# A change to a kernel

A Trainium2 kernel in raw Bass for eight cores. Each change is traced through the code before it is run; then its result is given, and at the end why.

## The inputs

From the reference program:

~~~python
D_MODEL = 2048
BATCH = 1
SEQ = 512
DEPTH = 1
CHUNK = 64
MIX_WIDTH = D_MODEL
HG_HEADS = 8
HG_HEAD_DIM = 128
HG_WIDTH = HG_HEADS * HG_HEAD_DIM
ATT_HEADS = 8
ATT_HEAD_DIM = 128
ATT_WIDTH = ATT_HEADS * ATT_HEAD_DIM
LEFT_CHUNKS = 8
BAND = (LEFT_CHUNKS + 1) * CHUNK
REL_CLIP = 128
D_FF = 5632
CONV_WIDTH = 3
PLE_DIM = 256
EPS = 1e-6
IN_SPLITS = (HG_WIDTH, HG_WIDTH, HG_WIDTH, HG_WIDTH, ATT_WIDTH, ATT_WIDTH, ATT_WIDTH)
IN_COLS = sum(IN_SPLITS)
kernel_name = "hybrid_hgrn2_chunkattn_convffn_ple"
_drawn_inputs = setup_inputs
def setup_inputs(seed: int = 0) -> dict:
    key = jax.random.key(seed)
    ks = jax.random.split(key, 20)
    f32 = jnp.float32
    nrm = lambda k, shape, s: jax.random.normal(k, shape, f32) * s
    return {
        "x": nrm(ks[0], (BATCH, SEQ, D_MODEL), 1.0),
        "p": nrm(ks[1], (DEPTH, BATCH, SEQ, PLE_DIM), 1.0),
        "norm_mix": 1.0 + nrm(ks[2], (DEPTH, D_MODEL), 0.02),
        "w_in": nrm(ks[3], (DEPTH, D_MODEL, IN_COLS), D_MODEL ** -0.5),
        "lb_logits": nrm(ks[4], (DEPTH + 1, HG_WIDTH), 0.5),
        "hg_norm": 1.0 + nrm(ks[5], (DEPTH, HG_HEAD_DIM), 0.02),
        "rel_bias": nrm(ks[6], (DEPTH, ATT_HEADS, 2 * REL_CLIP + 1), 0.5),
        "w_out": nrm(ks[7], (DEPTH, MIX_WIDTH, D_MODEL), MIX_WIDTH ** -0.5),
        "norm_ffn": 1.0 + nrm(ks[8], (DEPTH, D_MODEL), 0.02),
        "w_up": nrm(ks[9], (DEPTH, D_MODEL, 2 * D_FF), D_MODEL ** -0.5),
        "conv_w": nrm(ks[10], (DEPTH, CONV_WIDTH, 2 * D_FF), CONV_WIDTH ** -0.5),
        "conv_b": nrm(ks[11], (DEPTH, 2 * D_FF), 0.02),
        "w_down": nrm(ks[12], (DEPTH, D_FF, D_MODEL), D_FF ** -0.5),
        "norm_ple": 1.0 + nrm(ks[13], (DEPTH, D_MODEL), 0.02),
        "w_ple_gate": nrm(ks[14], (DEPTH, D_MODEL, D_MODEL), D_MODEL ** -0.5),
        "w_ple_proj": nrm(ks[15], (DEPTH, PLE_DIM, D_MODEL), PLE_DIM ** -0.5),
        "final_norm": 1.0 + nrm(ks[16], (D_MODEL,), 0.02),
    }
def setup_inputs(seed=0):
    import zlib
    import numpy as np
    out = dict(_drawn_inputs(seed))
    spreads = {}
    factors = {'norm_mix': 4.549,
     'hg_norm': 5.919,
     'norm_ffn': 12.469,
     'conv_b': 12.382,
     'norm_ple': 200.0,
     'final_norm': 24.528,
     'p': 8.0,
     'w_ple_gate': 8.0,
     'w_ple_proj': 8.0}
    for name, (base, spread) in spreads.items():
        noise = np.random.default_rng([zlib.crc32(name.encode()), seed]).standard_normal(out[name].shape)
        drawn = base * np.exp(spread * noise) if base else spread * noise
        out[name] = __import__('jax').numpy.asarray(drawn.astype(out[name].dtype))
    for name, factor in factors.items():
        out[name] = (out[name] * factor).astype(out[name].dtype)
    return out
~~~

## The kernel

This version passes the check below. Parts that the changes do not touch are left out, as marked.

~~~python
from contextlib import ExitStack
import concourse.bass as bass
from concourse import mybir
F32 = mybir.dt.float32
F32R = mybir.dt.float32r
U32 = mybir.dt.uint32
ALU = mybir.AluOpType
ACT = mybir.ActivationFunctionType
AX = mybir.AxisListType
CORES = 8
P = 128
S = 512
D = 2048
KT = D // P
HEADS = 8
OWN = S // CORES
HALO = 2
T = OWN + HALO
ST = S // P
HIST = S - P
Q0 = P - T
FFT = 5632 // P
PK = 2
EPS = 1e-6
LOWEST = -3.3895314e38
LEVELS = 8
GH = 4
# ... lines 28 to 34 stand in the diff
AHEAD = NHIGH - 1
DC = D // S
UC = FFT // 4
OWN_PARTS = [("AQ", 0), ("AQ", 1), ("OG", 0), ("OG", 1), ("RQ", 0), ("RQ", 1)]
OF = []
_own = [(_kind, _c, _k) for _kind, _c in OWN_PARTS for _k in range(8)]
OF += [("K", _h, _k) for _k in range(2) for _h in range(2)]
for (_kind, _h), _follow in zip([(_kind, _h) for _kind in "KF" for _h in range(HEADS)][2:],
                                [(0, 4), (4, 3)] + [(3, 2), (2, 3), (2, 2)] * 2 + [(3, 2), (4, 0)] + [(0, 0)] * 4):
    for _k in range(2):
        OF.append((_kind, _h, _k))
        OF += [_own.pop(0) for _ in range(_follow[_k])]
assert not _own
for _kind, _count, _halves in [
        ("V", 4, 8),
        ("O", DC, KT // 2),
        ("U", 2 * UC, KT // 2),
        ("D", DC, FFT // 2),
        ("G", DC, KT // 2)]:
    for _c in range(_count):
        OF += [(_kind, _c, _k) for _k in range(_halves)]
        if (_kind, _c) == ("D", 0):
            OF += [("E", _e, _k) for _e in range(DC) for _k in range(PK // 2)]
FIRST, LAST = {}, {}
for _n, (_kind, _c, _) in enumerate(OF):
    FIRST.setdefault((_kind, _c), _n)
    LAST[_kind, _c] = _n
HALVES = len(OF)
WHOLE = {("G", 0, 5), ("G", 1, 5), ("G", 2, 3), ("G", 2, 6), ("G", 3, 4), ("G", 3, 5)}
SPLIT_HALVES = [_n for _n in range(HALVES) if OF[_n] not in WHOLE]
SPLITS = {_n: _i for _i, _n in enumerate(SPLIT_HALVES)}
MIXER = FIRST["O", 0]
def step_after(n, us):
    left = us
    while left > 0:
        n += 1
        left -= 5.2 if OF[n][0] in "KFV" else 1.4
    return n
OWN_TURNS = [(kind, step_after(LAST[kind, c], 1.0), c) for kind, c in OWN_PARTS]
RQ_AT = OWN_PARTS.index(("RQ", 0))
AQ_T = [at for kind, at, _ in OWN_TURNS if kind == "AQ"]
SC_AT, PT_AT = [], []
KEYS_AT = []
for _h in range(HEADS):
    SC_AT.append(max([LAST["K", _h] + 2, AQ_T[_h // GH] + 1] + [x + 2 for x in SC_AT[-1:]]))
    KEYS_AT.append(max([LAST["K", _h] + 1] + [x + 1 for x in SC_AT[_h - 2:_h - 1] if _h >= 2]))
    PT_AT.append(max([step_after(SC_AT[-1], 3.5)] + [x + 1 for x in PT_AT[-1:]]))
LEVEL_AT = [LAST["F", 3] + 2, LAST["F", 7] + 2]
HIST_AT = [LEVEL_AT[0] + LEVELS + 1, LEVEL_AT[1] + LEVELS]
LB_AT = LAST["K", 0] + 10
REC_AT = [LAST["V", 0] + 2, LAST["V", 1] + 2]
ATT_AT = [LAST["V", 2] + 2, LAST["V", 3] + 2]
H_SQUARED = [LAST["O", DC - 1] + 4, LAST["D", DC - 1] + 1]
H_TURN = {}
for _r, _kind in enumerate("OD"):
    for _c in range(DC):
# ... lines 91 to 114 stand in the diff
    return ap.rearrange("p (b two m) -> p b two m", two=2, m=m)[:, :, 1, :]
def build(nc, xT, x_own, gains, w_all, lb_logits, hg_gain, bias_rows, halo_flag, conv, pT, masks, eye,
          gain_rows, outT):
    with ExitStack() as ctx:
        def sem(name):
            return ctx.enter_context(nc.semaphore(name))
        cursor = [(nc.sbuf_base + 63) // 64 * 64]
        def put(name, shape, dt=F32):
            size = 4
            for d in shape[1:]:
                size *= d
            off = cursor[0]
            cursor[0] += (size + 31) // 32 * 32
            return nc.alloc_sbuf_tensor_at(name, shape, dt, offset=off)
        ring, low_ring = [], []
        def put_unit(name):
            at = cursor[0]
            raw_unit = put(name, [P, UW])
            cursor[0] = at
            return raw_unit, put(f"{name}_lo", [P, UW], F32R)
        def add_unit(name):
# ... lines 136 to 141 stand in the diff
        tok_root = put("tok_root", [P, ST + 1])
        tok_rstd = put("tok_rstd", [P, ST + 1])
        gain = put("gain", [P, 4, KT])
        conv_c = put("conv_c", [P, 2 * FFT, 4])
        ones = put("ones", [P, P])
        ident = put("ident", [P, P])
        halo_first = put("halo_first", [P, T])
        lbl = put("lbl", [P, 2, HEADS])
        lb = put("lb", [P, 6, HEADS])
        hgn = put("hgn", [P, 1])
        flag = put("flag", [P, 1])
        eps = put("eps", [P, 1])
        neg_max = put("neg_max", [P, 2])
        row_sum = put("row_sum", [P, 2])
        row_inv = put("row_inv", [P, 2])
        ssq = put("ssq", [P, 3, DC])
        ss = put("ss", [P, 3])
        h_root = put("h_root", [P, 3])
        h_rstd = put("h_rstd", [P, 3])
        window_at = cursor[0]
        rstd = put("rstd", [P, S])
        mask = put("mask", [P, P + (LEVELS - 1) * P // 2])
        window_end, cursor[0] = cursor[0], window_at
        n_hi = put("n_hi", [P, KT, T], F32R)
        assert cursor[0] <= window_end
        cursor[0] = window_at
        gain_row = put("gain_row", [P, D // 2])
        assert cursor[0] <= window_end
        cursor[0] = window_end
        p_own = put("p_own", [P, PK, OWN])
        y_at = cursor[0]
        y = put("y", [P, KT, T])
        y_end, cursor[0] = cursor[0], y_at
        y_lo = put("y_lo", [P, KT, T], F32R)
        cursor[0] = y_at
        f_tmp = put("f_tmp", [P, 4, OWN])
        silu = put("silu", [P, 4, OWN])
        p_hi = put("p_hi", [P, PK, OWN], F32R)
        p_lo = put("p_lo", [P, PK, OWN], F32R)
        assert cursor[0] <= y_end
        cursor[0] = y_end
        score_at = cursor[0]
        sq = [put(f"sq{i}", [P, S]) for i in range(SQUARES)]
        sq_sum = put("sq_sum", [P, S])
        cursor[0] = score_at
        own_tok = [put(f"own_tok{i}", [P, S]) for i in range(2)]
        cursor[0] = score_at
# ... lines 189 to 194 left out
        cursor[0] = head_at
# ... lines 196 to 200 left out
        cursor[0] = score_at
# ... lines 202 to 204 left out
        tap = [[put(f"tap{half}_{i}", [P, 4, OWN]) for i in range(3)] for half in range(2)]
        cursor[0] = tap_at
        n_both = put("n_both", [P, KT, 2 * OWN], F32R)
        h_sq = put("h_sq", [P, S])
        assert cursor[0] <= score_at + 2 * 4 * UW
        cursor[0] = score_at
        spare = [put_unit(f"spare{i}") for i in range(4)]
        after_spare = cursor[0]
        cursor[0] = head_end
# ... lines 214 to 216 left out
        cursor[0] = bias_at
        qg = [put(f"qg{g}", [P, S]) for g in range(2)]
        kg = [put(f"kg{g}", [P, S]) for g in range(2)]
        fg = [put(f"fg{g}", [P, 1024]) for g in range(2)]
        assert cursor[0] <= bias_end and after_spare <= bias_end
        cursor[0] = bias_end
        xs_at = cursor[0]
        xs = put("xs", [P, KT, S])
        xs_end = cursor[0] + 128
        cursor[0] = xs_at
        iv = put("iv", [P, ST, S])
        gate = put("gate", [P, HEADS, T])
        prob_t = put("prob_t", [P, HEADS, ST, T])
        hist_at = cursor[0]
        k_hist = [put(f"k_hist{g}", [P, GH, HIST]) for g in range(2)]
        assert cursor[0] <= xs_end
        cursor[0] = xs_at
        aq = put("aq", [P, HEADS, T])
        cursor[0] = xs_end - 4 * UW
        spare.append(put_unit("spare4"))
        cursor[0] = xs_end - 4 * UW - 4 * KT * T
        assert cursor[0] >= hist_at
        y_hi = put("y_hi", [P, KT, T], F32R)
        cursor[0] -= 4 * KT * T + 4 * UW
        spare.append(put_unit("spare5"))
        cursor[0] = xs_end - 2 * 4 * UW - 4 * KT * T - 4 * S
        first_h_sq = put("first_h_sq", [P, S])
        cursor[0] = after_spare
        n_f = put("n_f", [P, KT, T])
        cursor[0] = after_spare
        n_lo = put("n_lo", [P, KT, T], F32R)
        h_at = cursor[0] = (cursor[0] + 63) // 64 * 64
        h = put("h", [P, D])
        rows_at = cursor[0]
        f_both = put("f_both", [P, FFT, 2 * OWN], F32R)
        assert cursor[0] <= xs_end
        cursor[0] = rows_at
        out_row = [put(f"out_row{c}", [P, S]) for c in range(DC - 1)]
        late_row = put("late_row", [P, D // 2])
# ... lines 256 to 267 stand in the diff
        cursor[0] = a_end
        assert cursor[0] <= nc.sbuf_usable_end, (cursor[0], nc.sbuf_usable_end)
        bank = [ctx.enter_context(nc.psum_tensor(f"bank{i}", [P, S], F32)) for i in range(8)]
        unit_in = [sem(f"unit_in{i}") for i in range(PLACES)]
        piece_in = [sem(f"piece_in{i}") for i in range(4)]
        first_in = [sem(f"first_in{i}") for i in range(2)]
        piece_hi = sem("piece_hi")
        piece_lo = sem("piece_lo")
        last_in_half = [sem(f"last_in_half{i}") for i in range(2)]
        x_in = [sem(f"x_in{i}") for i in range(8)]
        gain_in = sem("gain_in")
        const_in = sem("const_in")
        h_in = sem("h_in")
        row_in = sem("row_in")
        consts = sem("consts")
        nh_ready = sem("nh_ready")
        nl_ready = sem("nl_ready")
        sq_ready = sem("sq_ready")
        sq_added = sem("sq_added")
        ms_done = sem("ms_done")
        root_ready = sem("root_ready")
        rstd_ready = sem("rstd_ready")
        hi_ready = sem("hi_ready")
        lo_ready = sem("lo_ready")
        half_done = sem("half_done")
        tile_read = sem("tile_read")
        own_copied = sem("own_copied")
        own_turned = sem("own_turned")
        own_ready = sem("own_ready")
        dve_steps = sem("dve_steps")
        lb_step = sem("lb_step")
        lb_exp = sem("lb_exp")
        sc_done = sem("sc_done")
        sc_read = sem("sc_read")
        sc_max = sem("sc_max")
        sc_exp = sem("sc_exp")
        sc_prob = sem("sc_prob")
        pt_done = sem("pt_done")
        pt_copied = sem("pt_copied")
# ... lines 307 to 315 left out
        iv_act = sem("iv_act")
        iv_dve = sem("iv_dve")
        mix_done = sem("mix_done")
        hg_og = sem("hg_og")
        hg_sq = sem("hg_sq")
        hg_ms = sem("hg_ms")
        hg_root = sem("hg_root")
        y_ready = sem("y_ready")
        y_att = sem("y_att")
        yh_ready = sem("yh_ready")
        yl_ready = sem("yl_ready")
        h_ready = sem("h_ready")
        h_squared = sem("h_squared")
        h_summed = sem("h_summed")
        h_turned = sem("h_turned")
        h_factored = sem("h_factored")
        order_ready = sem("order_ready")
        h_sorted = sem("h_sorted")
        nf_ready = sem("nf_ready")
        n_high = sem("n_high")
        n_ready = sem("n_ready")
        u_copied = sem("u_copied")
        u_turned = sem("u_turned")
        taps_ready = sem("taps_ready")
        last_tap = sem("last_tap")
        pool_steps = sem("pool_steps")
        conv_ready = sem("conv_ready")
        silu_done = sem("silu_done")
        f_ready = sem("f_ready")
        fh_ready = sem("fh_ready")
        fl_ready = sem("fl_ready")
        ph_ready = sem("ph_ready")
        pl_ready = sem("pl_ready")
        gu_ready = sem("gu_ready")
        gate_summed = sem("gate_summed")
        gs_ready = sem("gs_ready")
        row_moved = sem("row_moved")
        row_applied = sem("row_applied")
# ... lines 354 to 371 stand in the diff
        def tile_bank(t):
            return bank[4 + t if t < 2 else t % 2]
        def row_gain(c):
            return (gain_row, late_row)[c // 2][0:OWN, c % 2 * S:c % 2 * S + S]
        block = ctx.enter_context(nc.Block())
        @block.sync
        def _(sp):
# ... lines 379 to 388 stand in the diff
                load_piece(1, part)
            load_x(2)
            load_x(3)
            load_half(2)
# ... lines 393 to 414 stand in the diff
                sp.dma_start(outT[:, cols], h[0:OWN, cols]).then_inc(stored, 16)
            sp.wait_ge(stored, 16 * DC)
        @block.gpsimd
        def _(pool):
            nc.gpsimd.memset(ones[:], 1.0)
            nc.gpsimd.memset(eps[:], EPS).then_inc(consts, 1)
            for j in range(2 * UC):
                c, half = divmod(j, 2)
                t0, t1, t2 = (tap[half][i][:] for i in range(3))
                pool.wait_ge(taps_ready, j + 1)
                nc.gpsimd.tensor_tensor(t1, t1, t0, ALU.add).then_inc(pool_steps, 1)
                pool.wait_ge(last_tap, j + 1)
                pool.wait_ge(pool_steps, j + 1)
                nc.gpsimd.tensor_tensor(t2, t2, t1, ALU.add).then_inc(conv_ready, 1)
                if half:
                    pool.wait_ge(conv_ready, j + 1)
                    pool.wait_ge(silu_done, c + 1)
                    if c:
                        pool.wait_ge(fl_ready, c)
                    nc.gpsimd.tensor_tensor(f_tmp[:], silu[:], t2, ALU.mult).then_inc(f_ready, 1)
                    pool.wait_ge(fh_ready, c + 1)
                    nc.gpsimd.tensor_tensor(f_both[:, 4 * c:4 * c + 4, OWN:], f_tmp[:],
                                            f_both[:, 4 * c:4 * c + 4, 0:OWN].bitcast(F32), ALU.subtract).then_inc(fl_ready, 1)
            pool.wait_ge(row_in, 16)
            pool.wait_ge(half_done, LAST["D", DC - 1] + 1)
            nc.gpsimd.tensor_copy(late_row[0:OWN, :], gain_row[OWN:2 * OWN, :]).then_inc(row_moved, 1)
            for c in range(DC - 1):
                cols = slice(S * c, S * c + S)
                if c == DC - 2:
                    pool.wait_ge(row_moved, 1)
                pool.wait_ge(h_ready, 2 * DC + c + 1)
                nc.gpsimd.tensor_tensor(out_row[c][0:OWN, :], h[0:OWN, cols], row_gain(c),
                                        ALU.mult).then_inc(row_applied, 1)
        @block.scalar
        def _(act):
            def high(n):
                act.wait_ge(*landed(n))
                if SPLITS[n] >= NHIGH:
                    act.wait_ge(half_done, SPLIT_HALVES[SPLITS[n] - NHIGH] + 1)
                nc.scalar.activation(high_part(n), raw(n), ACT.Copy).then_inc(hi_ready, 1)
            def high_piece(i, part):
                cols = slice(part * HW // 2, (part + 1) * HW // 2)
                act.wait_ge(piece_in[2 * part + i], 16)
                nc.scalar.activation(w_hi[i][:, cols], raw(i)[:, cols], ACT.Copy).then_inc((piece_hi, hi_ready)[part], 1)
# ... lines 459 to 462 left out
            def copy_own(i, kind, c):
                act.wait_ge(half_done, LAST[kind, c] + 1)
# ... lines 465 to 470 left out
            def take_own(i, kind, c):
# ... lines 472 to 475 left out
                elif kind == "RQ":
# ... lines 477 to 531 left out
            def root_h(r, tokens):
                act.wait_ge(h_summed, r + 1)
                nc.scalar.activation(h_root[0:tokens, r:r + 1], ss[0:tokens, r:r + 1], ACT.Sqrt, bias=eps[0:tokens, :],
                                     scale=1.0 / D).then_inc(root_ready, 1)
# ... lines 536 to 540 left out
            def copy_u(j):
                act.wait_ge(half_done, LAST["U", j] + 1)
# ... lines 543 to 548 left out
            def tap_last(j):
# ... lines 550 to 553 left out
                for k in range(4):
                    at = 4 * j + k
                    inst = nc.scalar.activation(tap[half][2][:, k, :], bank[2 + half][:, k * T + HALO:(k + 1) * T],
                                                ACT.Identity, bias=conv_c[:, at, 3:4], scale=conv_c[:, at, 2:3])
# ... lines 558 to 566 left out
            def upper_gate(c):
                act.wait_ge(half_done, LAST["G", c] + 1)
# ... lines 569 to 571 left out
            def sigmoid_gate(c):
# ... lines 573 to 578 left out
                else:
                    act.wait_ge(half_done, HALVES)
# ... lines 581 to 587 left out
            for m in range(KT):
                if m % 2 == 0:
                    act.wait_ge(x_in[m // 2], 16)
                nc.scalar.activation(a_hi[:, m, :], xs[:, m, :], ACT.Copy,
# ... lines 592 to 609 left out
            for m in range(12, KT):
# ... lines 611 to 621 left out
            nc.scalar.activation(root[:], bank[7][:], ACT.Sqrt, bias=eps[:], scale=1.0 / D)
            nc.scalar.activation(tok_root[:, 0:ST], bank[6][:, 0:2 * ST].rearrange("p (j two) -> p j two", two=2)[:, :, 0],
                                 ACT.Sqrt, bias=eps[:], scale=1.0 / D)
            nc.scalar.activation(tok_root[0:T, ST:ST + 1], bank[6][0:T, 2 * ST:2 * ST + 1],
                                 ACT.Sqrt, bias=eps[0:T, :], scale=1.0 / D).then_inc(root_ready, 1)
            for n in range(1, HALVES + 5):
                for c in range(4):
                    if n == LAST["V", c] + 1:
                        copy_values(c)
                for i, (kind, _, c) in enumerate(OWN_TURNS):
# ... lines 632 to 638 left out
                if 6 < n + AHEAD < HALVES and n > 1 and n + AHEAD in SPLITS:
# ... lines 640 to 643 left out
                for i, (kind, at, c) in enumerate(OWN_TURNS):
                    if n == at + 1:
# ... lines 646 to 668 left out
                if n == LAST["U", 2 * UC - 1] + 2:
                    act.wait_ge(half_done, LAST["U", 2 * UC - 1] + 1)
                    act.dma_start(gain_row[:], gain_rows).then_inc(row_in, 16)
                for c in range(DC):
                    if n == LAST["O", c] + 1:
                        square_h(0, c, T)
                    if n == LAST["D", c] + 1:
# ... lines 676 to 679 left out
                for j in range(2 * UC):
                    if n == LAST["U", j] + 1:
                        copy_u(j)
                    if n == LAST["U", j] + 7:
                        tap_last(j)
                    if j % 2 == 0 and n == LAST["U", j] + 11:
                        silu_gate(j // 2)
                    if j % 2 == 1 and n == LAST["U", j] + 12:
                        f_high(j // 2)
                if n == LAST["O", DC - 1] + 2:
                    act.wait_ge(half_done, LAST["O", DC - 1] + 1)
# ... lines 691 to 699 left out
            for c in range(2):
                cols = slice(S * c, S * c + S)
                act.wait_ge(h_factored, 3)
                act.wait_ge(row_applied, c + 1)
                nc.scalar.activation(h[0:OWN, cols], out_row[c][0:OWN, :], ACT.Copy,
                                     scale=h_rstd[0:OWN, 2:3]).then_inc(res_act, 1)
            for i, done in ((1, res_act), (3, res_dve)):
                cols = slice(S * i, S * i + S)
                act.wait_ge(done, 2)
                act.dma_start(outT[:, cols], h[0:OWN, cols]).then_inc(stored, 16)
        @block.vector
        def _(dve):
# ... lines 712 to 717 left out
            def low(n):
                dve.wait_ge(hi_ready, SPLITS[n] + 1)
                nc.vector.tensor_tensor(low_part(n), raw(n), high_part(n).bitcast(F32),
                                        ALU.subtract).then_inc(lo_ready, 1)
            def low_piece(i, part):
                cols = slice(part * HW // 2, (part + 1) * HW // 2)
                dve.wait_ge(*((piece_hi, i + 1) if part == 0 else (hi_ready, i + 1)))
                nc.vector.tensor_tensor(low_part(i)[:, cols], raw(i)[:, cols], w_hi[i][:, cols].bitcast(F32),
                                        ALU.subtract).then_inc((piece_lo, lo_ready)[part], 1)
            def window_low(m):
                dve.wait_ge(nh_ready, m + 1)
                nc.vector.scalar_tensor_tensor(a_lo[:, m, :], xs[:, m, :], gain[:, 0, m:m + 1],
                                               a_hi[:, m, :].bitcast(F32), ALU.mult, ALU.subtract).then_inc(nl_ready, 1)
# ... lines 731 to 747 left out
            def evac_tile(t, dst):
                dve.wait_ge(half_done, (LAST["K", t] if t < HEADS else LAST["F", t - HEADS]) + 1)
# ... lines 750 to 776 left out
            def decays(hd):
                g, at = hd // GH, hd % GH * P
# ... lines 779 to 781 left out
                nc.vector.tensor_scalar(fg[g][:, at:at + P], f_sig[:, HIST:S], rest, low_b, ALU.mult, ALU.add)
                nc.vector.tensor_scalar(kg[g][:, at:at + P], k_sig[:, HIST:S], rest, None, ALU.mult)
# ... lines 784 to 790 left out
            def halves(buf, m):
                return buf[:, 0:S].rearrange("p (b two m) -> p b two m", two=2, m=m)
            def level(g, lvl):
# ... lines 794 to 807 left out
                qv, kv = halves(q, m), halves(k, m)
# ... lines 809 to 821 left out
            def copy_values(c):
                if c:
                    dve.wait_ge(mix_done, c)
                for j in (1, 3):
                    dve.wait_ge(*((iv_done, (ST - 1) * c + j + 1) if j < ST - 1 else (half_done, LAST["V", c] + 1)))
# ... lines 827 to 842 left out
            def y_low(i):
                dve.wait_ge(yh_ready, i + 1)
                cols = slice(GH * i, GH * i + GH)
                nc.vector.tensor_tensor(y_lo[:, cols, :], y[:, cols, :], y_hi[:, cols, :].bitcast(F32),
                                        ALU.subtract).then_inc(yl_ready, 1)
            def add_out(c):
                if c == 0:
                    dve.wait_ge(h_in, 16)
                dve.wait_ge(half_done, LAST["O", c] + 1)
                cols = h[0:T, S * c:S * c + S]
                nc.vector.tensor_tensor(cols, cols, bank[c][0:T, :], ALU.add).then_inc(h_ready, 1)
            def add_down(c):
                dve.wait_ge(half_done, LAST["D", c] + 1)
                cols = h[0:OWN, S * c:S * c + S]
                step(nc.vector.tensor_tensor(cols, cols, bank[4 + c][0:OWN, :], ALU.add))
                settle()
                nc.vector.tensor_tensor(cols, cols, bank[4 + c][OWN:2 * OWN, :], ALU.add).then_inc(h_ready, 1)
# ... lines 860 to 907 left out
            def apply_gate(c):
                dve.wait_ge(gs_ready, c + 1)
                dve.wait_ge(half_done, LAST["E", c] + 1)
# ... lines 911 to 913 left out
                cols = h[0:OWN, S * c:S * c + S]
                nc.vector.tensor_tensor(cols, cols, sig, ALU.add).then_inc(h_ready, 1)
# ... lines 916 to 921 left out
            for m in range(KT):
# ... lines 923 to 938 left out
            for m in range(12, KT):
# ... lines 940 to 946 left out
            for n in range(1, HALVES + 5):
                for c in range(4):
                    if n == LAST["V", c] + 1:
                        copy_values(c)
                for c in range(DC):
                    if n == LAST["O", c] + 1:
                        add_out(c)
                    if n == LAST["D", c] + 1:
# ... lines 955 to 964 left out
                if n == LAST["D", DC - 1] + 1:
                    low(n + AHEAD - 1)
                if 6 < n + AHEAD < HALVES and n > 1 and n != LAST["D", DC - 1] and n + AHEAD in SPLITS:
# ... lines 968 to 994 left out
                for j in range(2 * UC):
                    if n == LAST["U", j] + 6:
# ... lines 997 to 1008 left out
            cols = slice(2 * S, 3 * S)
            dve.wait_ge(row_moved, 1)
            dve.wait_ge(row_applied, 3)
            nc.vector.tensor_scalar(h[0:OWN, cols], out_row[2][0:OWN, :], h_rstd[0:OWN, 2:3], None,
                                    ALU.mult).then_inc(res_dve, 1)
            cols = slice(3 * S, 4 * S)
            nc.vector.scalar_tensor_tensor(h[0:OWN, cols], h[0:OWN, cols], h_rstd[0:OWN, 2:3], row_gain(DC - 1),
                                           ALU.mult, ALU.mult).then_inc(res_dve, 1)
        @block.tensor
        def _(pe):
            def parts(n, kk, width):
                cols = slice(kk * width, (kk + 1) * width)
                return high_part(n)[:, cols], low_part(n)[:, cols]
            def window_tile(n, kind, i, k):
# ... lines 1023 to 1026 left out
                for kk in range(8):
                    kt = 8 * k + kk
                    hi, lo = parts(n, kk, P)
                    nc.tensor.matmul(out, hi, a_hi[:, kt, :], start=kt == 0, stop=False)
                    nc.tensor.matmul(out, hi, a_lo[:, kt, :], start=False, stop=False)
                    mm = nc.tensor.matmul(out, lo, a_hi[:, kt, :], start=False, stop=kt == KT - 1)
                return mm
            def first_tiles(k):
                for kk in range(8):
                    kt = 8 * k + kk
                    pe.wait_ge(nl_ready, kt + 1)
                    for i in range(2):
                        n = 2 * k + i
                        pe.wait_ge(*((piece_lo, i + 1) if kt < 4 else (lo_ready, n + 1)))
                        out = tile_bank(i)[:]
                        hi, lo = parts(n, kk, P)
                        nc.tensor.matmul(out, hi, a_hi[:, kt, :], start=kt == 0, stop=False)
                        nc.tensor.matmul(out, hi, a_lo[:, kt, :], start=False, stop=False)
                        mm = nc.tensor.matmul(out, lo, a_hi[:, kt, :], start=False, stop=kt == KT - 1)
                        if kk == 7:
                            mm.then_inc(half_done, 1)
            def window_values(n, c, k):
                for kk in range(2):
                    kt = 2 * k + kk
                    hi, lo = parts(n, kk, S)
                    for j in range(ST):
                        if kt == 0 and c == 0:
# ... lines 1054 to 1057 left out
                        if kt == 0 and c:
                            pe.wait_ge(iv_act if j % 2 == 0 else iv_dve, 2 * (c - 1) + j // 2 + 1)
                        x_hi, x_lo = a_hi[:, kt, j * P:(j + 1) * P], a_lo[:, kt, j * P:(j + 1) * P]
                        nc.tensor.matmul(bank[j][:], x_hi, hi, start=kt == 0, stop=False)
                        nc.tensor.matmul(bank[j][:], x_lo, hi, start=False, stop=False)
                        mm = nc.tensor.matmul(bank[j][:], x_hi, lo, start=False, stop=kt == KT - 1)
                        if kt == KT - 1 and j < ST - 1:
                            mm.then_inc(iv_done, 1)
                return mm
            def own_columns(n, k, out, x_hi, x_lo, t0, t1, tiles, ready=None):
                for kk in range(2):
                    kt = 2 * k + kk
                    if ready is not None:
                        pe.wait_ge(ready[0], ready[1] + kt // 4 + 1)
                    hi, lo = parts(n, kk, S)
                    nc.tensor.matmul(out, x_hi[:, kt, t0:t1], hi, start=kt == 0, stop=False)
                    nc.tensor.matmul(out, x_lo[:, kt, t0:t1], hi, start=False, stop=False)
                    mm = nc.tensor.matmul(out, x_hi[:, kt, t0:t1], lo, start=False, stop=kt == tiles - 1)
                return mm
            def paired_columns(n, k, out, both, tiles, ready):
                for kk in range(2):
                    kt = 2 * k + kk
                    if ready is not None:
                        pe.wait_ge(ready[0], ready[1] + kt // 4 + 1)
                    hi, lo = parts(n, kk, S)
                    if kt < tiles - 1:
                        nc.tensor.matmul(out[:], both[:, kt, :], hi, start=kt == 0, stop=False)
                    mm = nc.tensor.matmul(out[0:OWN, :], both[:, kt, 0:OWN], lo, start=False, stop=False)
                    if kt == tiles - 1:
                        mm = nc.tensor.matmul(out[:], both[:, kt, :], hi, start=False, stop=True)
                return mm
            def whole_columns(n, i, k):
                for kk in range(2):
                    kt = 2 * k + kk
                    mm = nc.tensor.matmul(bank[4 + i][0:OWN, :], n_f[:, kt, 0:OWN], raw(n)[:, kk * S:(kk + 1) * S],
                                          start=False, stop=kt == KT - 1)
                return mm
            def half_unit(n):
                kind, i, k = OF[n]
                if n in SPLITS:
                    pe.wait_ge(lo_ready, SPLITS[n] + 1)
                else:
                    pe.wait_ge(*landed(n))
                if kind in "KF":
                    mm = window_tile(n, kind, i, k)
                elif kind == "V":
                    mm = window_values(n, i, k)
                elif kind in ("AQ", "RQ", "OG"):
                    s = OWN_PARTS.index((kind, i))
                    if k == 0 and s >= 2:
                        pe.wait_ge(own_copied, s - 1)
                    mm = own_columns(n, k, bank[2 + s % 2][0:T, :], a_hi, a_lo, S - T, S, KT)
                elif kind == "O":
                    if k == 0:
                        pe.wait_ge(iv_dve if i % 2 else iv_act, 6 + i // 2 + 1)
                    mm = own_columns(n, k, bank[i][0:T, :], y_hi, y_lo, 0, T, KT, (yl_ready, 0) if i == 0 else None)
                elif kind == "U":
                    if k == 0:
                        pe.wait_ge(*((u_copied, i - 1) if i >= 2 else (h_ready, i + 1)))
                    mm = own_columns(n, k, bank[i % 2][0:T, :], n_hi, n_lo, 0, T, KT, (n_ready, 0) if i == 0 else None)
                elif kind == "D":
                    mm = paired_columns(n, k, bank[4 + i], f_both, FFT, (fl_ready, 0) if i == 0 else None)
                elif kind == "E":
# ... lines 1121 to 1124 left out
                else:
                    if n not in SPLITS:
                        mm = whole_columns(n, i, k)
                    elif i < DC - 1:
                        mm = paired_columns(n, k, bank[4 + i], n_both, KT, (n_ready, DC) if i == 0 else None)
                    else:
                        mm = own_columns(n, k, bank[4 + i][0:OWN, :], n_both[:, :, 0:OWN], n_both[:, :, OWN:], 0, OWN, KT)
                mm.then_inc(half_done, 1)
            def window_norm():
                pe.wait_ge(sq_added, KT - 1)
                pe.wait_ge(consts, 1)
                nc.tensor.matmul(bank[7][:], ones[:], sq_sum[:], start=True, stop=True)
                for j in range(ST + 1):
                    cols = slice(j * P, (j + 1) * P) if j < ST else slice(S - T, S)
                    mm = nc.tensor.matmul(bank[6][0:cols.stop - cols.start, 2 * j:2 * j + 2], sq_sum[:, cols],
# ... lines 1140 to 1162 left out
            def level(g, lvl):
# ... lines 1164 to 1173 left out
                for c in range(GH):
                    cols = slice(c * P, (c + 1) * P)
                    if lvl == 0:
                        mm = nc.tensor.matmul(dst[:, cols], kg[g][:, cols], qg[g][:, cols], start=True, stop=True)
                    else:
                        m = 2 ** (lvl - 1)
                        out = dst[:, c * P // 2:(c + 1) * P // 2].rearrange("p (b m) -> p b m", m=m)
                        mm = nc.tensor.matmul(out, kg[g][:, cols], odd_blocks(qg[g][:, cols], m), start=True, stop=True)
                mm.then_inc(lvl_done, 1)
            def history(g):
# ... lines 1184 to 1189 left out
                for i in range(GH):
                    for j in range(ST - 1):
                        at = (i % 2 * (ST - 1) + j) * T
                        mm = nc.tensor.matmul(bank[4 + i // 2][:, at:at + T], k_hist[g][:, i, j * P:(j + 1) * P],
# ... lines 1194 to 1224 left out
            def turn_h(r, c):
# ... lines 1226 to 1229 left out
                for k in range(4):
                    kt = 4 * c + k
                    mm = nc.tensor.transpose(bank[4 + c][:, k * tokens:(k + 1) * tokens],
                                             h[0:tokens, kt * P:(kt + 1) * P], ident[0:tokens, 0:tokens])
# ... lines 1234 to 1248 left out
            for n in range(4, HALVES):
# ... lines 1250 to 1256 left out
                for i, (_, at, _) in enumerate(OWN_TURNS):
                    if n == at:
# ... lines 1259 to 1269 left out
                    if n == REC_AT[g]:
                        mix_recurrence(g)
                    if n == REC_AT[g] + 1:
                        sum_o(g)
                    if n == ATT_AT[g]:
                        mix_attention(g)
                for j in range(2 * UC):
                    if n == LAST["U", j] + 4:
                        turn_u(j)
def kernel(x, p, norm_mix, w_in, lb_logits, hg_norm, rel_bias, w_out, norm_ffn,
           w_up, conv_w, conv_b, w_down, norm_ple, w_ple_gate, w_ple_proj, final_norm):
    import numpy as np
    import concourse.bacc as bacc
    from concourse.bass_utils import run_bass_kernel_spmd as run
    f32 = [np.asarray(a) for a in (x, p, norm_mix, w_in, lb_logits, hg_norm, rel_bias, w_out, norm_ffn,
                                   w_up, conv_w, conv_b, w_down, norm_ple, w_ple_gate, w_ple_proj, final_norm)]
    (x, p, norm_mix, w_in, lb_logits, hg_norm, rel_bias, w_out, norm_ffn,
     w_up, conv_w, conv_b, w_down, norm_ple, w_ple_gate, w_ple_proj, final_norm) = f32
    c = np.ascontiguousarray
    WIDTH = HEADS * P
    def tiles(part, hd):
        at = part * WIDTH + hd * P
        return w_in[0][:, at:at + P].reshape(KT, P, P).transpose(1, 0, 2).reshape(P, 2, HW).transpose(1, 0, 2)
    def chunk(w, c):
        return w[:, S * c:S * c + S].reshape(-1, 2, P, S).transpose(0, 2, 1, 3).reshape(-1, P, HW)
    PARTS = {"RQ": 0, "F": 1, "I": 2, "OG": 3, "AQ": 4, "K": 5, "AV": 6}
    halves = []
    segment = {}
    for kind, i, k in OF:
        if k == 0:
            if kind in "KF":
                segment[kind, i] = tiles(PARTS[kind], i)
            elif kind == "V":
                segment[kind, i] = chunk(w_in[0], PARTS["I" if i < 2 else "AV"] * 2 + i % 2)
            elif kind in PARTS:
                segment[kind, i] = chunk(w_in[0], PARTS[kind] * 2 + i)
            elif kind == "U":
                segment[kind, i] = chunk(w_up[0], i % 2 * UC + i // 2)
# ... lines 1308 to 1314 stand in the diff
    lbt = lb_logits.reshape(2, HEADS, P).transpose(2, 0, 1)
    s, t = np.arange(P)[:, None], np.arange(P)[None, :]
    lv = [s == t] + [(s // (2 * m) == t // (2 * m)) & (s // m % 2 == 0) & (t // m % 2 == 1)
                     for m in (1, 2, 4, 8, 16, 32, 64)]
    lv = [lv[0]] + [b.reshape(P, -1, 2, m)[:, :, 1].reshape(P, P // 2)
                    for b, m in zip(lv[1:], (1, 2, 4, 8, 16, 32, 64))]
    masks = np.concatenate(lv, axis=1).astype(np.float32)
    window = np.concatenate([np.arange(HIST)[::-1], np.arange(HIST, S)])
    own_pos = np.arange(S - T, S)
    clip = (rel_bias.shape[2] - 1) // 2
    rel_or_none = np.concatenate([rel_bias[0], np.full((HEADS, 1), LOWEST, np.float32)], axis=1)
    shared = {
        "in_gains": gains, "in_weights": stream, "in_lb": lbt, "in_hgn": hg_norm.reshape(P, 1),
        "in_conv": cv, "in_masks": masks, "in_eye": np.eye(P, dtype=np.float32),
        "in_gain_rows": np.repeat(final_norm.reshape(2, D // 2), OWN, axis=0),
    }
    shared = {n: c(a) for n, a in shared.items()}
    padded = np.concatenate([np.zeros((S, D), np.float32), x[0]], axis=0)
    maps = []
    for core in range(CORES):
        first = OWN * (core + 1) - S
        xw = padded[first + S:first + 2 * S]
        same_or_before = own_pos[:, None] // OWN >= window[None, :] // OWN
        seen = same_or_before & (window[None, :] + first >= 0)
        rel = np.clip(own_pos[:, None] - window[None, :], -clip, clip) + clip
        rel = np.where(seen, rel, 2 * clip + 1)
        own = {
            "in_x": xw[window].reshape(S, KT, P).transpose(2, 1, 0),
            "in_x_own": np.concatenate([xw[own_pos[HALO:]], xw[own_pos[:HALO]]], axis=0),
            "in_bias": rel_or_none[:, rel].transpose(1, 0, 2),
            "in_flag": np.where(np.arange(P)[:, None] >= HALO, 1.0, float(core > 0)).astype(np.float32),
            "in_p": p[0, 0, OWN * core:OWN * (core + 1)].reshape(OWN, PK, P).transpose(2, 1, 0),
        }
        maps.append({**shared, **{n: c(a) for n, a in own.items()}})
    names = ["in_x", "in_x_own", "in_gains", "in_weights", "in_lb", "in_hgn", "in_bias", "in_flag", "in_conv",
             "in_p", "in_masks", "in_eye", "in_gain_rows"]
    nc = bacc.Bacc("TRN2", target_bir_lowering=False, num_devices=1, dynamic_dma_scratch_size=1024)
    args = [nc.dram_tensor(n, maps[0][n].shape, mybir.dt.from_np(maps[0][n].dtype), kind="ExternalInput").ap()
            for n in names]
    out = nc.dram_tensor("out_t", (OWN, D), F32, kind="ExternalOutput").ap()
    build(nc, *args, out)
    r = run(nc, maps, core_ids=list(range(CORES)))
    return c(np.concatenate([r.results[core]["out_t"] for core in range(CORES)], axis=0).reshape(1, S, D))
~~~

## The check

Each version is built for the chip and then run in the instruction-level simulator with its race detector on. The run must end, and the outputs must be finite and agree with the reference within bounds. A version can fail by a data race, a semaphore race, a deadlock, NaN or inf, wrong values, a read of memory that it has not written, or a refusal by the build. The simulator fills memory that was never written with NaN and refuses most reads of bytes that still belong to an earlier tile.

## Change 1, to the kernel above

~~~diff
--- before.py
+++ after.py
@@ -28,7 +28,7 @@
 SQUARES = 6
 EARLY_SQ = {4: 0, 6: 1, 8: 2, 10: 3, 12: 4}
 RING = 7
-QUARTERS = 8
+PAIRS = KT // 2
 UW = 2048
 HW = UW // 2
 NHIGH = 6
@@ -91,24 +91,41 @@
         H_TURN[LAST[_kind, _c] + (3 if _c < DC - 1 else 2)] = (_r, _c)
 assert KEYS_AT == sorted(KEYS_AT) and KEYS_AT[-1] <= LAST["F", 0]
 assert LEVEL_AT[0] + LEVELS <= LEVEL_AT[1] and LEVEL_AT[1] + LEVELS <= REC_AT[0]
-FIRST_FREE = [0] * RING + [FIRST["V", 3] + 2 * (_i // 2) + 2 for _i in range(QUARTERS)]
+FIRST_FREE = [0] * RING + [OF.index(("V", 3, _k)) + 1 for _k in range(PAIRS)]
 FIRST_FREE += [REC_AT[1] + 3] * 2 + [HIST_AT[1] + 2] * 3 + [LAST["V", 3] + 4]
-LAST_HELD = [HALVES] * (RING + QUARTERS) + [LAST["U", 0]] * 2 + [HALVES] * 2 + [LAST["U", 14], LAST["U", 2]]
+LAST_HELD = [HALVES] * (RING + PAIRS) + [LAST["U", 0]] * 2 + [HALVES] * 2 + [LAST["U", 14], LAST["U", 2]]
 PLACES = len(FIRST_FREE)
+TWINS = [_i for _i in range(0, RING - 1, 2)] + [RING + _i for _i in range(0, PAIRS, 2)] + [RING + PAIRS, RING + PAIRS + 2]
+ALONE = [_i for _i in range(PLACES) if _i not in TWINS and _i - 1 not in TWINS]
+TWIN_PART = (FIRST["U", 1] // 2, LAST["D", 2] // 2)
 def place_units():
-    free_after, held = list(FIRST_FREE), [None] * PLACES
-    slot_of, load_of, before = [], [], []
+    free_after, used = list(FIRST_FREE), [False] * PLACES
+    slot_of, transfer_of, transfers = [], [], []
     count = [0] * PLACES
-    for u in range(HALVES // 2):
-        i = min((at, i) for i, at in enumerate(free_after) if LAST_HELD[i] > 2 * u)[1]
-        assert free_after[i] < 2 * u or u < RING
-        slot_of.append(i)
-        before.append(held[i])
-        count[i] += 1
-        load_of.append(count[i])
-        held[i] = u
-        free_after[i] = 2 * u + 2
-    return slot_of, load_of, before
+    u = 0
+    while u < HALVES // 2:
+        choices = [(free_after[i], 1, i) for i in range(PLACES) if LAST_HELD[i] > 2 * u]
+        if TWIN_PART[0] <= u < TWIN_PART[1]:
+            choices = [(at, k, i) for at, k, i in choices if i in ALONE]
+            choices += [(max(free_after[i:i + 2]), 2, i) for i in TWINS if min(LAST_HELD[i:i + 2]) > 2 * u + 2]
+        at, units, i = min(choices)
+        assert at < 2 * u or u < RING
+        if u >= 2:
+            count[i] += 1
+        transfers.append((u, units, i, count[i], at if all(used[i:i + units]) else None))
+        for k in range(units):
+            slot_of.append(i + k)
+            transfer_of.append(len(transfers) - 1)
+            used[i + k] = True
+            free_after[i + k] = 2 * (u + k) + 2
+        u += units
+    return slot_of, transfer_of, transfers
+class Rows:
+    def __init__(self, pairs):
+        self.pairs = pairs
+    def __getitem__(self, at):
+        rows, kt, cols = at
+        return self.pairs[kt // 2][rows, kt % 2, cols]
 def level_offset(m):
     return 1024 - 1024 // m
 def odd_blocks(ap, m):
@@ -136,6 +153,7 @@
             raw_unit, low_unit = put_unit(name)
             ring.append(raw_unit)
             low_ring.append(low_unit)
+        ring_at = cursor[0]
         for i in range(RING):
             add_unit(f"ring{i}")
         w_hi = [put(f"w_hi{i}", [P, HW], F32R) for i in range(NHIGH)]
@@ -256,12 +274,26 @@
         assert cursor[0] <= xs_end
         cursor[0] = xs_end
         a_at = cursor[0]
-        a_hi = put("a_hi", [P, KT, S], F32R)
-        a_lo = put("a_lo", [P, KT, S], F32R)
+        hi_pairs, lo_pairs = [], []
+        for i in range(PAIRS):
+            pair_at = cursor[0]
+            hi_pairs.append(put(f"a_hi{i}", [P, 2, S], F32R))
+            lo_pairs.append(put(f"a_lo{i}", [P, 2, S], F32R))
+            pair_end, cursor[0] = cursor[0], pair_at
+            add_unit(f"ring{RING + i}")
+            assert cursor[0] == pair_end
+        a_hi, a_lo = Rows(hi_pairs), Rows(lo_pairs)
         a_end = cursor[0]
-        for i in range(QUARTERS):
-            cursor[0] = a_at + i % 2 * (a_end - a_at) // 2 + i // 2 * 4 * UW
-            add_unit(f"ring{RING + i}")
+        spare_at = [score_at + i * 4 * UW for i in range(4)]
+        twin_at = {i: ring_at + i * 4 * UW for i in TWINS if i < RING}
+        twin_at.update({RING + i: a_at + i * 4 * UW for i in range(0, PAIRS, 2)})
+        twin_at.update({RING + PAIRS + i: spare_at[i] for i in (0, 2)})
+        after_pairs = cursor[0]
+        twin = {}
+        for i, at in twin_at.items():
+            cursor[0] = at
+            twin[i] = put(f"twin{i}", [P, 2 * UW])
+        cursor[0] = after_pairs
         for raw_unit, low_unit in spare:
             ring.append(raw_unit)
             low_ring.append(low_unit)
@@ -354,18 +386,25 @@
         res_act = sem("res_act")
         res_dve = sem("res_dve")
         stored = sem("stored")
-        slot_of, load_of, before = place_units()
+        slot_of, transfer_of, transfers = place_units()
         def landed(n):
             if 2 <= n < 4:
                 return first_in[n - 2], 16
             if n >= HALVES - 2:
                 return last_in_half[n - HALVES + 2], 16
-            return unit_in[slot_of[n // 2]], 16 * (load_of[n // 2] - (slot_of[n // 2] < 2))
+            _, _, i, count, _ = transfers[transfer_of[n // 2]]
+            return unit_in[i], 16 * count
         def raw(n):
             at = n % 2 * HW
-            return ring[slot_of[n // 2]][:, at:at + HW]
+            u, units, i, _, _ = transfers[transfer_of[n // 2]]
+            if units == 2:
+                return twin[i][:, (n // 2 - u) * UW + at:(n // 2 - u) * UW + at + HW]
+            return ring[i][:, at:at + HW]
         def high_part(n):
             return w_hi[SPLITS[n] % NHIGH][:]
+        def from_stream(u, units):
+            size = P * UW
+            return w_all[u * size:(u + units) * size].rearrange("(p c) -> p c", p=P)
         def low_part(n):
             at = n % 2 * HW
             return low_ring[slot_of[n // 2]][:, at:at + HW]
@@ -379,10 +418,10 @@
             def load_x(i):
                 sp.dma_start(xs[:, 2 * i:2 * i + 2, :], xT[:, 2 * i:2 * i + 2, :]).then_inc(x_in[i], 16)
             def load_half(n):
-                sp.dma_start(raw(n), w_all[n // 2][:, n % 2 * HW:n % 2 * HW + HW]).then_inc(landed(n)[0], 16)
+                sp.dma_start(raw(n), from_stream(n // 2, 1)[:, n % 2 * HW:n % 2 * HW + HW]).then_inc(landed(n)[0], 16)
             def load_piece(i, part):
                 cols = slice(i * HW + part * HW // 2, i * HW + (part + 1) * HW // 2)
-                sp.dma_start(ring[0][:, cols], w_all[0][:, cols]).then_inc(piece_in[2 * part + i], 16)
+                sp.dma_start(ring[0][:, cols], from_stream(0, 1)[:, cols]).then_inc(piece_in[2 * part + i], 16)
             for part in range(2):
                 load_x(part)
                 load_piece(0, part)
@@ -393,22 +432,22 @@
             load_half(3)
             for i in range(4, 8):
                 load_x(i)
-            for u in range(2, HALVES // 2):
-                if before[u] is not None:
-                    sp.wait_ge(half_done, 2 * before[u] + 2)
-                elif slot_of[u] == PLACES - 1:
+            for u, units, i, count, free_after in transfers[2:]:
+                if free_after is not None:
+                    sp.wait_ge(half_done, free_after)
+                elif i == PLACES - 1:
                     sp.wait_ge(y_att, 2)
-                elif slot_of[u] >= RING + QUARTERS + 2:
+                elif i >= RING + PAIRS + 2:
                     sp.wait_ge(hist_done, 2)
-                elif slot_of[u] >= RING + QUARTERS:
+                elif i >= RING + PAIRS:
                     sp.wait_ge(y_ready, 2)
-                elif slot_of[u] >= RING:
-                    sp.wait_ge(half_done, FIRST["V", 3] + 2 * ((slot_of[u] - RING) // 2) + 2)
+                elif i >= RING:
+                    sp.wait_ge(half_done, FIRST_FREE[i])
                 if u == HALVES // 2 - 1:
                     load_half(2 * u)
                     load_half(2 * u + 1)
                 else:
-                    sp.dma_start(ring[slot_of[u]][:], w_all[u]).then_inc(unit_in[slot_of[u]], 16)
+                    sp.dma_start((twin[i] if units == 2 else ring[i])[:], from_stream(u, units)).then_inc(unit_in[i], 16)
             for i, done in ((2, res_dve), (0, res_act)):
                 cols = slice(S * i, S * i + S)
                 sp.wait_ge(done, 1)
@@ -1308,7 +1347,8 @@
             else:
                 segment[kind, i] = chunk({"O": w_out, "D": w_down, "E": w_ple_proj, "G": w_ple_gate}[kind][0], i)
         halves.append(segment[kind, i][k:k + 1])
-    stream = np.concatenate(halves, axis=0).reshape(HALVES // 2, 2, P, HW).transpose(0, 2, 1, 3).reshape(-1, P, UW)
+    units = np.concatenate(halves, axis=0).reshape(HALVES // 2, 2, P, HW).transpose(0, 2, 1, 3).reshape(-1, P, UW)
+    stream = np.concatenate([units[u:u + k].transpose(1, 0, 2).ravel() for u, k, _, _, _ in place_units()[2]])
     up_order = np.array([4 * c + half * FFT + k for c in range(UC) for half in range(2) for k in range(4)])
     cv = np.concatenate([conv_w[0], conv_b], axis=0).reshape(4, 2 * FFT, P)[:, up_order].transpose(2, 1, 0)
     gains = np.concatenate([norm_mix, norm_ffn, norm_ple, final_norm[None]], axis=0).reshape(4, KT, P).transpose(2, 0, 1)
~~~

### Trace

1. The hunks in order.
- Constants: `QUARTERS` goes and `PAIRS = KT // 2` = 8 arrives, the same number.
- Placement: `FIRST_FREE` and `LAST_HELD` get per-pair entries. `TWINS`, `ALONE` and `TWIN_PART` are new. `place_units` returns transfers of one or two units, and `Rows` wraps the split a_hi/a_lo.
- `ring_at` is recorded.
- SBUF: a_hi and a_lo become eight pairs each, interleaved. Ring slot RING+i lies on pair i, and `twin` tensors alias two neighbouring slots.
- `landed` and `raw` are rewritten, and `from_stream` is new.
- SP loads and their waits on half_done, y_att, hist_done and y_ready are rewritten.
- Host: the stream becomes 1-D, and twin transfers are stored row-interleaved.

2. Space and overlay. A pair is 2*512*4 = 4096 B of hi plus 4096 B of lo, 8192 B in all. A unit is UW*4 = 8192 B. `assert cursor[0] == pair_end` therefore holds, and a_end stays at a_at + 65536, so nothing grows.

`add_unit` appends slots 7..14 in order. The later loop appends the spares as 15..20, so `ring[i]` matches the indices of `FIRST_FREE` (7+8+2+3+1 = 21).

3. Do the twin tensors cover the right two slots? TWINS = 0, 2, 4, 7, 9, 11, 13, 15, 17, and ALONE = 6, 19, 20. Ring units are put one after the other from ring_at, so slot 2 is at ring_at + 2*8192. Slots 7.. follow from a_at. spare0..3 are put from score_at straight after `cursor[0] = score_at`.

In `raw`, the second unit of a twin reads column UW + at. `low_part` uses `low_ring[i+1]`, which starts 8192 B later: the same bytes. The in-place subtraction keeps exactly equal input and output addresses. The cursor is restored from `after_pairs`.

4. Does `Rows` serve every printed use? Among these are `a_hi[:, m, :]`, `a_lo[:, m, :]`, `a_hi[:, kt, :]`, `a_lo[:, kt, :]`, `x_hi[:, kt, t0:t1]` and `a_hi[:, kt, j * P:(j + 1) * P]`. All use a three-part index with an integer in the middle, and `kt // 2`, `kt % 2` reach the right row. `.bitcast` is applied to the returned slice. Innermost runs stay contiguous and the partition dim stays 128. Some lines that may use a_hi are left out; they are not judged.

5. Is a pair still being read when its slot is first loaded? `FIRST_FREE[7+k]` is OF.index(("V",3,k))+1. V3 half k reads kt = 2k and 2k+1, exactly pair k, in hi and lo. Every K, F and own half comes before V in OF.

SP waits with `sp.wait_ge(half_done, FIRST_FREE[i])`, and the half's last matmul increments half_done. The skill page on TensorE says matmuls complete in program order, so all reads of that pair are over. This closes.

6. Numbers for the schedule. K/F take 32 halves and own 48, so V is 80..111, O 112..143, U 144..319, D0 320..341, E 342..345, D1 346..367, D2 368..389, D3 390..411 and G 412..443. HALVES = 444, or 222 units. TWIN_PART = (152//2, 389//2) = (76, 194).

Ring trips: u=7 takes slot 0 with free 2, and SP waits half_done ≥ 2, which is correct. HIST_AT[1]+2 is about 91, so u=52, 53, 54 take 17, 18, 19 (first use, waiting `hist_done`). 15 and 16 are free at 100 and go to u=60 and 61. Slots 7..14 become free at 105..112 and are all taken between about u=64 and u=75.

7. Could a twin contain one used and one unused slot, so that `all(used[...])` is false and only a first-use wait is issued? By the walk, at u=76 only slot 20 is unused, and it is ALONE. It goes to u=76 and waits `sp.wait_ge(y_att, 2)` as the old branch did for PLACES-1. The twin (15,16) is barred, since LAST_HELD = 151 is not above 154. Every other twin has both slots used, so its wait is max(free_after).

8. Twin trips. At u=77, slots (4,5) held u=56 and 57, so the wait is half_done ≥ 116; units 77 and 78 are written. At u=79 slot 6 is single (118). At u=80, (0,1) has maximum 126. A middle trip, u=95: (4,5) is free at 2*78+2 = 158, against 2u = 190. Both slots' raw readers (ACT high, DVE low) precede the PE half through hi_ready and lo_ready, so half_done covers them.

Could the wait deadlock against the lookahead of 5 halves on ACT and DVE? The slack is about 30 halves in the twin part and 12 in the early ring, beyond that lookahead. Every transfer needs only halves before at < 2u, as the assert states. No cycle appears.

9. Held limits. Slot 19 stays single and obeys 2u < LAST U14 = 263. Slot 20 obeys 167 and therefore serves only u=76. Twins test `min(LAST_HELD[i:i + 2]) > 2 * u + 2`, which is right for the second unit. n_both is asserted within score_at + 2*4*UW, so it misses spares 2 and 3, used by twin 17.

10. Semaphores. A twin increments `unit_in[i]` by 16 once, and both units' `landed` name that i and count through transfer_of. Singles in slot i+1 use `unit_in[i+1]`. Units 0 and 1 do not count because of `if u >= 2`, matching the separate piece_in and first_in. Could two loads share one semaphore in flight? A new load on i waits until the former unit in i has been consumed, which comes after its full landing. The DMA page's warning about a shared in-flight semaphore is therefore met. The last unit, u=221, is single because 221 ≥ 194, and it uses last_in_half.

11. Stream layout. `units[u:u + k].transpose(1, 0, 2).ravel()` is P by k*UW, row-major. `from_stream` takes elements u*P*UW to (u+k)*P*UW and views them "(p c) -> p c", so the columns agree with the twin. Offsets hold because each transfer occupies k*P*UW elements. load_half and load_piece address units 0, 1 and 221, all single. The destination is 128 partitions of 16 KiB contiguous runs, far below the 65,535-descriptor limit of the DMA page.

12. Dropped names: `before`, `load_of` and `QUARTERS` appear in no printed line of the new version. `place_units()[2]` in `kernel` unpacks five fields, as they were appended.

13. Weighing. No fault was found. The riskiest new access is the 2 MiB twin DMA over two slots whose old units ended at different times; it is closed by `max(free_after[i:i + 2])` feeding `sp.wait_ge(half_done, free_after)`. What remains is any uses of a_hi in left-out lines and the builder's handling of a 1-D DRAM tensor. The forecast is a pass.

Verdict before the run: it passes the check (chance of passing: 90 in 100).

### Result

The version passed the check. It also gave the right result on a Trainium2 chip.

## Why change 1 passed

A near version read memory that it had not written, or went out of bounds:

~~~text
RuntimeError: Attempt to read data for sbuf tensor ring4_57 (id: 14) accessed memory that's potentially conflicting with
  - twin4_199 (line 145, 
~~~

From that version to this one:

~~~diff
--- before.py
+++ after.py
@@ -397,5 +397,8 @@
         def raw(n):
             at = n % 2 * HW
-            return ring[slot_of[n // 2]][:, at:at + HW]
+            u, units, i, _, _ = transfers[transfer_of[n // 2]]
+            if units == 2:
+                return twin[i][:, (n // 2 - u) * UW + at:(n // 2 - u) * UW + at + HW]
+            return ring[i][:, at:at + HW]
         def high_part(n):
             return w_hi[SPLITS[n] % NHIGH][:]
~~~

The riskiest place is a twin transfer's second life. One DMA writes `twin4`, whose bytes also belong to `ring4` and `ring5`, and ACT and DVE then read them through `raw(n)`. The rule that decides, from the near version's message, is that the simulator refuses most reads through one tensor name of bytes whose latest writer used another.

`if units == 2:` returns `twin[i]` at column `(n // 2 - u) * UW + at`; otherwise `ring[i]` is returned. Readers and DMA therefore share one name. The near version always returned `ring[slot_of[n // 2]]`; its run stopped reading `ring4_57`, in conflict with `twin4_199`. That fits the placement: the first twin is u=77, on slots 4 and 5. The addresses were equal in both versions, so only the name differed. Whether the chip would have minded is not run for that version; the same addresses suggest not.

The other risks close too. `max(free_after[i:i + 2])` makes the DMA wait until both slots are consumed (116 for u=77), `FIRST_FREE` of 105 to 112 frees each a_hi/a_lo pair after its last V matmul, and the host ravels each pair in the layout `from_stream` reads.

The trace in hindsight. The forecast was right. Step 3 decided it, with steps 5 to 8: it quotes the twin column in `raw`, and recounting gives the same slots, halves and waits (76, 194, 116, 126, 158). Step 3 closed the matter by addresses alone; it did not ask which tensor name the reader uses against the writer, the very thing the near version broke. Step 13 ranked the DMA wait highest instead. Any uses of a_hi in left-out lines (step 4) and the 1-D DRAM view (step 13) rested on unseen behaviour; the pass settles both for the simulator, and the correct chip result supports the layout.

To carry over. When a DMA starts writing two adjacent slots through a new aliased tensor, check that every read of those bytes, until another instruction rewrites them, goes through that same tensor in each mode, besides checking addresses and slot-free waits.
